# Hybrid layer: differential attention, memory cross-attention, gated linear recurrence, output projection

A Trainium2 kernel in Tile, and a series of changes to it. Each change is traced through the code, then its result is given.

The kernel normalizes and transposes the rows of `x` and `mem`, then projects `mem` in a loop of its own and `x` pair by pair in `project`, two chunks of 512 tokens at a time, and `mm3` multiplies operands that were split into high and low float32r parts. Event functions such as `ev_qk`, `ev_xa` and `ev_rg` evacuate PSUM with Scalar and Vector instructions, and `later` and `tick` defer the following stages of cross-attention and recurrence. Attention runs as generators: `s_steps` makes scores and weights, `t_steps` transposes them and multiplies by values, and paced pumps interleave these steps with the projection and with `out_proj`. Intermediate results go through the DRAM tiles `QD`, `VD`, `GD` and `YD`. Semaphores generated from the tracked reads and writes of each tile order the engines, and the slots of each tag limit how far work runs ahead.

## The inputs

The reference program's inputs, by name, type and shape:

~~~text
x: float32 [1, 2048, 1024]
mem: float32 [1, 256, 1024]
g_pre: float32 [1024]
g_mem: float32 [1024]
w_in: float32 [1024, 4096]
w_mem_kv: float32 [1024, 1024]
conv_w: float32 [4, 512]
conv_b: float32 [512]
w_rg_a: float32 [8, 64, 64]
b_rg_a: float32 [512]
w_rg_x: float32 [8, 64, 64]
b_rg_x: float32 [512]
lru_lambda: float32 [512]
lambda_q1: float32 [64]
lambda_k1: float32 [64]
lambda_q2: float32 [64]
lambda_k2: float32 [64]
g_subln: float32 [128]
w_out: float32 [1536, 1024]
g_post: float32 [1024]
~~~

## The kernel

This version passes the check below.

~~~python
import math
from contextlib import ExitStack
import concourse.bass as bass
import concourse.tile as tile
from concourse import mybir
from concourse._compat import with_exitstack
from concourse.masks import make_identity
F32 = mybir.dt.float32
F32R = mybir.dt.float32r
AF = mybir.ActivationFunctionType
ALU = mybir.AluOpType
AX = mybir.AxisListType
D = 1024
SEQ = 2048
KB = D // 128
CH = 512
NCH = SEQ // CH
NT = SEQ // 128
NMEM = 256
EPS = 1e-6
LAMBDA_INIT = 0.8 - 0.6 * math.exp(-0.3 * 0.0)
XA_SCALE = 128.0 ** -0.5
DA_SCALE = 0.125
NEG = -1e30
PAIRS = (
    [("qk", h, (8 + h, 12 + h)) for h in (0, 1)]
    + [("v", 0, (16, 17))]
    + [("qk", h, (8 + h, 12 + h)) for h in (2, 3)]
    + [("v", 1, (18, 19)), ("g", 0, (20, 21)), ("g", 1, (22, 23))]
    + [("xa", h, (28 + h, 24 + h)) for h in range(4)]
    + [("rg", b, (b, 4 + b)) for b in range(4)]
)
MEM_PAIRS = [(0, 1), (2, 3), (4, 5), (6, 7)]
V_GPRE, V_GMEM, V_CW, V_CB, V_BA, V_BX, V_LRU, V_SUB, V_N = 0, 8, 16, 32, 36, 40, 44, 48, 49
@with_exitstack
def hybrid_layer(
    ctx: ExitStack,
    tc: tile.TileContext,
    x: bass.AP,
    mem: bass.AP,
    w_in: bass.AP,
    w_mem: bass.AP,
    w_out: bass.AP,
    w_rg: bass.AP,
    vecs: bass.AP,
    lams: bass.AP,
    g_post: bass.AP,
    out: bass.AP,
):
    nc = tc.nc
    PS = bass.MemoryType.PSUM
    const = ctx.enter_context(tc.tile_pool(name="const", bufs=1))
    tiny = ctx.enter_context(tc.tile_pool(name="tiny", bufs=3))
    big = ctx.enter_context(tc.tile_pool(name="big", bufs=6))
    pe = ctx.enter_context(tc.tile_pool(name="pe", bufs=6))
    pw = ctx.enter_context(tc.tile_pool(name="pw", bufs=6))
    p4 = ctx.enter_context(tc.tile_pool(name="p4", bufs=8))
    pt_p = ctx.enter_context(tc.tile_pool(name="pt", bufs=2))
    praw = ctx.enter_context(tc.tile_pool(name="praw", bufs=3))
    p2 = ctx.enter_context(tc.tile_pool(name="p2", bufs=7))
    psM = ctx.enter_context(tc.tile_pool(name="psM", bufs=2, space=PS))
    psS = ctx.enter_context(tc.tile_pool(name="psS", bufs=3, space=PS))
    psO = ctx.enter_context(tc.tile_pool(name="psO", bufs=1, space=PS))
    psT = ctx.enter_context(tc.tile_pool(name="psT", bufs=2, space=PS))
    dr = ctx.enter_context(tc.tile_pool(name="dr", bufs=1, space=bass.MemoryType.DRAM))
    def f4(name, shape=(128, 1024), dt=F32, pool=p4):
        return pool.tile(list(shape), dt, tag="f4", name=name)
    def f2(name, shape=(128, 516), dt=F32):
        return p2.tile(list(shape), dt, tag="f2", name=name)
    def bigt(name, shape, dt=F32R):
        return big.tile(list(shape), dt, tag="big", name=name)
    def ps_m(name, shape=(128, 512)):
        return psM.tile(list(shape), F32, tag="M", name=name)
    def ps_s(name, shape=(128, 512)):
        return psS.tile(list(shape), F32, tag="S", name=name)
    def ps_o(name, shape=(128, 512)):
        return psO.tile(list(shape), F32, tag="O", name=name)
    def ps_t(name, shape=(128, 512)):
        return psT.tile(list(shape), F32, tag="T", name=name)
    def asf(ap):
        return ap.bitcast(F32)
    QD = [[[dr.tile([2, 128, CH], F32, name=f"QD{h}{w}{c}") for c in range(NCH)] for w in range(2)]
          for h in range(4)]
    VD = [[dr.tile([128, 2, 4, 128], F32, name=f"VD{h}{c}") for c in range(NCH)] for h in range(4)]
    GD = [[dr.tile([128, CH], F32, name=f"GD{h}{c}") for c in range(NCH)] for h in range(4)]
    YD = [[dr.tile([4, 128, 4, 128], F32, name=f"YD{g}{c}") for c in range(NCH)] for g in range(3)]
    ident = const.tile([128, 128], F32, name="ident")
    ones_r = const.tile([128, 128], F32R, name="ones_r")
    cmask = const.tile([128, 128], F32, name="cmask")
    vec = const.tile([128, V_N], F32, name="vec")
    lam_in = f2("lam_in", (128, 4, 64))
    lam_s = f2("lam_s", (128, 2, 64))
    sp = const.tile([128, 6, 4], F32, name="sp")
    nlam = const.tile([128, 1], F32, name="nlam")
    epsb = const.tile([128, 1], F32, name="epsb")
    nsp8 = const.tile([128, 4], F32, name="nsp8")
    nsp16 = const.tile([128, 4], F32, name="nsp16")
    gsub = const.tile([128, 1], F32, name="gsub")
    tinyb = const.tile([128, 1], F32, name="tinyb")
    nbias = const.tile([128, 8], F32, name="nbias")
    carry = const.tile([128, 4], F32, name="carry")
    halo = const.tile([128, 4, 3], F32, name="halo")
    def setup():
        nc.scalar.preload_act_table_set("natural_log_exp_and_others")
        nc.scalar.dma_start(vec, vecs)
        nc.scalar.dma_start(lam_in, lams.unsqueeze(0).to_broadcast([128, 4, 64]))
        make_identity(nc, ident)
        nc.gpsimd.memset(cmask, 0.0)
        nc.gpsimd.affine_select(
            out=cmask, in_=cmask, pattern=[[-1, 128]], compare_op=ALU.is_ge,
            fill=NEG, base=0, channel_multiplier=1)
        nc.vector.memset(epsb, EPS)
        nc.vector.memset(tinyb, 1e-37)
        nc.vector.tensor_scalar(ones_r, ident, 0.0, 1.0, op0=ALU.mult, op1=ALU.add)
    def setup2():
        s = lam_s
        d = sp[:, 0, 0:2]
        lv = lam_in.rearrange("p (a b) d -> p a b d", b=2)
        nc.vector.tensor_mul(s, lv[:, :, 0, :], lv[:, :, 1, :])
        nc.vector.tensor_reduce(out=d, in_=s, op=ALU.add, axis=AX.X)
        nc.scalar.activation(d, d, AF.Exp)
        nc.vector.tensor_sub(nlam, d[:, 1:2], d[:, 0:1])
        nc.vector.tensor_scalar_add(nlam, nlam, -LAMBDA_INIT)
        L = vec[:, V_LRU:V_LRU + 4]
        neg, ab, z, s1, s2, acc = (sp[:, i, :] for i in range(6))
        nc.vector.tensor_scalar_mul(neg, L, -1.0)
        nc.vector.tensor_max(ab, L, neg)
        nc.scalar.activation(z, ab, AF.Exp, scale=-1.0)
        nc.vector.tensor_scalar_add(s1, z, 2.0)
        nc.vector.reciprocal(s1, s1)
        nc.vector.tensor_mul(s1, s1, z)
        nc.vector.tensor_mul(s2, s1, s1)
        nc.vector.memset(acc, 2.0 / 15)
        for n in (13, 11, 9, 7, 5, 3, 1):
            nc.vector.tensor_mul(acc, acc, s2)
            nc.vector.tensor_scalar_add(acc, acc, 2.0 / n)
        nc.vector.tensor_mul(acc, acc, s1)
        nc.vector.tensor_scalar_max(neg, neg, 0.0)
        nc.vector.tensor_add(acc, acc, neg)
        nc.vector.tensor_scalar_mul(nsp8, acc, -8.0)
        nc.vector.tensor_scalar_mul(nsp16, acc, -16.0)
        nc.vector.tensor_scalar_mul(nbias, vec[:, V_BA:V_BA + 8], -1.0)
        nc.vector.tensor_scalar_mul(gsub, vec[:, V_SUB:V_SUB + 1], 1.0 - LAMBDA_INIT)
    clock = [0]
    pending = []
    def later(dt, fn):
        pending.append([clock[0] + dt, len(pending), fn])
    def tick():
        clock[0] += 1
        while True:
            due = [p for p in pending if p[0] <= clock[0]]
            if not due:
                return
            for p in due:
                pending.remove(p)
                p[2]()
    def flush():
        while pending:
            tick()
    def split_weight(raw, hi, lo):
        nc.vector.tensor_copy(hi, raw)
        nc.gpsimd.tensor_sub(lo, raw, asf(hi))
    def load_piece(src):
        raw = praw.tile([128, 512], F32, tag="raw", name="wraw")
        nc.sync.dma_start(raw, src)
        return raw
    def conv_piece(raw):
        w = f4("wp", (128, 2, 2, 256), F32R, pw)
        split_weight(raw, w[:, 0].rearrange("p a b -> p (a b)"), w[:, 1].rearrange("p a b -> p (a b)"))
        return w
    def mm3(o, wh, wl, xh, xl, first, last):
        nc.tensor.matmul(o, wh, xh, start=first, stop=False)
        nc.tensor.matmul(o, wl, xh, start=False, stop=False)
        nc.tensor.matmul(o, wh, xl, start=False, stop=last)
    def rsqrt_mean(r, ss, n):
        v = tiny.tile(list(r.shape), F32, tag="rsv", name="rsv")
        t = tiny.tile(list(r.shape), F32, tag="rst", name="rst")
        nc.gpsimd.tensor_scalar(v, ss, 1.0 / n, EPS, op0=ALU.mult, op1=ALU.add)
        nc.scalar.activation(r, v, AF.Ln)
        nc.scalar.activation(r, r, AF.Exp, scale=-0.5)
        nc.gpsimd.tensor_mul(t, r, r)
        nc.gpsimd.tensor_mul(t, t, v)
        nc.gpsimd.tensor_scalar(t, t, -0.5, 1.5, op0=ALU.mult, op1=ALU.add)
        nc.gpsimd.tensor_mul(r, r, t)
    def sigmoid(o, z, nb=0.0):
        nc.scalar.activation(o, z, AF.Exp, scale=-1.0, bias=nb)
        nc.scalar.activation(o, o, AF.Ln, bias=1.0)
        nc.scalar.activation(o, o, AF.Exp, scale=-1.0)
    def norm_rows(tiles):
        n = len(tiles)
        ss = tiny.tile([128, n], F32, tag="ss", name="ss")
        for i, p in enumerate(tiles):
            junk = f4("junk", pool=p4)
            nc.scalar.activation(junk, p, AF.Square, accum_out=ss[:, i:i + 1])
        yield
        r = tiny.tile([128, n], F32, tag="rs", name="rs")
        rsqrt_mean(r, ss, D)
        for i, p in enumerate(tiles):
            nc.vector.tensor_scalar_mul(p, p, r[:, i:i + 1])
        yield
    def transpose_norm(tiles, dst, gcol):
        n = len(tiles)
        for kb in range(KB):
            t = ps_t("xt", (128, n, 128))
            for i in range(n):
                nc.tensor.transpose(t[:, i, :], tiles[i][:, kb * 128:kb * 128 + 128], ident)
            tf = t.rearrange("p a b -> p (a b)")
            g = vec[:, gcol + kb:gcol + kb + 1]
            nc.scalar.activation(dst[0][:, kb, :], tf, AF.Copy, scale=g)
            nc.vector.scalar_tensor_tensor(dst[1][:, kb, :], tf, g, asf(dst[0][:, kb, :]),
                                           op0=ALU.mult, op1=ALU.subtract)
            yield
    def run(gen, n=None):
        k = 0
        for _ in gen:
            k += 1
            if n is not None and k >= n:
                return True
        return False
    def load_rows(src, n, name):
        ts = []
        for i in range(n):
            t = f4(name, pool=pe)
            nc.sync.dma_start(t, src[i * 128:(i + 1) * 128, :])
            ts.append(t)
        return ts
    def new_hnT(c):
        hnT[c] = [bigt(f"hnT{c}{l}", (128, KB, CH)) for l in range(2)]
    def prep_x(c, rows):
        yield from norm_rows(rows)
        yield from transpose_norm(rows, hnT[c], V_GPRE)
    hnT = {}
    setup()
    mrows = load_rows(mem, 2, "memx")
    mraw = [load_piece(w_mem[i]) for i in range(4)]
    new_hnT(0)
    xr0 = load_rows(x, 4, "xrow")
    mT = bigt("memT", (128, 2, KB, NMEM))
    memT = [mT[:, 0], mT[:, 1]]
    setup2()
    run(norm_rows(mrows))
    run(transpose_norm(mrows, memT, V_GMEM))
    kmh = f4("kmh", (128, 4, NMEM), F32R)
    kml = f4("kml", (128, 4, NMEM), F32R)
    vmh = f4("vmh", (128, 2, 512), F32R)
    vml = f4("vml", (128, 2, 512), F32R)
    gen0 = prep_x(0, xr0)
    wpc = [conv_piece(r) for r in mraw]
    nraw = []
    xr1 = None
    for p in range(4):
        for half in range(2):
            if p < 3:
                nraw.append(load_piece(w_mem[4 * (p + 1) + 2 * half]))
                nraw.append(load_piece(w_mem[4 * (p + 1) + 2 * half + 1]))
            else:
                nraw.append(load_piece(w_in[2 * half]))
                nraw.append(load_piece(w_in[2 * half + 1]))
            o = ps_m("kv", (128, 256))
            for kb in range(KB):
                w = wpc[kb // 2]
                if p < 2:
                    cs = slice(half * 128, half * 128 + 128)
                    mm3(o, w[:, 0, kb % 2, cs], w[:, 1, kb % 2, cs],
                        memT[0][:, kb, :], memT[1][:, kb, :], kb == 0, kb == KB - 1)
                else:
                    tk = slice(half * 128, half * 128 + 128)
                    mm3(o, memT[0][:, kb, tk], memT[1][:, kb, tk], w[:, 0, kb % 2, :], w[:, 1, kb % 2, :],
                        kb == 0, kb == KB - 1)
            if p < 2:
                hi, lo = kmh[:, 2 * p + half, :], kml[:, 2 * p + half, :]
            else:
                cs = slice((p - 2) * 256, (p - 2) * 256 + 256)
                hi, lo = vmh[:, half, cs], vml[:, half, cs]
            nc.scalar.copy(hi, o)
            nc.vector.tensor_sub(lo, o, asf(hi))
            if p == 1 and half == 0:
                xr1 = load_rows(x[512:1024, :], 4, "xrow")
            run(gen0, 2)
        wpc = [conv_piece(r) for r in nraw]
        nraw = []
    run(gen0)
    state = {}
    def ev_qk(h, c, which, o):
        t = f4("qkhl", (128, 2, CH), F32R)
        if which == 0:
            nc.scalar.activation(t[:, 0], o, AF.Copy, scale=DA_SCALE)
            nc.vector.scalar_tensor_tensor(t[:, 1], o, DA_SCALE, asf(t[:, 0]), op0=ALU.mult, op1=ALU.subtract)
        else:
            nc.scalar.copy(t[:, 0], o)
            nc.vector.tensor_sub(t[:, 1], o, asf(t[:, 0]))
        nc.sync.dma_start(QD[h][which][c].rearrange("l p t -> p l t"), asf(t))
    def ev_v(hp, c, half, o):
        t = f4("vhl", (128, 2, 2, 2, 128), F32R)
        ov = o.rearrange("p (t h d) -> p h t d", t=2, h=2)
        for hh in range(2):
            nc.scalar.copy(t[:, 0, hh], ov[:, hh])
            nc.vector.tensor_sub(t[:, 1, hh], ov[:, hh], asf(t[:, 0, hh]))
        for hh in range(2):
            nc.sync.dma_start(VD[2 * hp + hh][c][:, :, 2 * half:2 * half + 2, :], asf(t[:, :, hh]))
    def ev_g(hp, c, half, o):
        t = f2("gs", (128, CH))
        sigmoid(t, o)
        nc.vector.tensor_mul(t, o, t)
        nc.sync.dma_start(GD[2 * hp + half][c], t)
    def store_y(g, k, c, y):
        nc.sync.dma_start(YD[g][c][:, :, k, :].rearrange("t p k -> p t k"),
                          y.rearrange("p (t k) -> p t k", k=128))
    def ev_xa(h, c, which, o):
        if which == 0:
            sg = f2("xag", (128, CH))
            sigmoid(sg, o)
            nc.vector.tensor_mul(sg, o, sg)
            state["xag"] = sg
            return
        sg = state.pop("xag")
        q = f4("xaq", (128, 2, CH), F32R)
        nc.scalar.copy(q[:, 0], o)
        nc.vector.tensor_sub(q[:, 1], o, asf(q[:, 0]))
        later(1, lambda: xa_s(h, c, q, sg))
    def xa_s(h, c, q, sg):
        P = f4("xap", (128, 4, 256))
        nm = tiny.tile([128, 4], F32, tag="xam", name="xam")
        l = tiny.tile([128, 4], F32, tag="xal", name="xal")
        for j in range(2):
            s = ps_s("xas", (128, 2, 256))
            for b in range(2):
                i = 2 * j + b
                ts = slice(i * 128, i * 128 + 128)
                mm3(s[:, b, :], q[:, 0, ts], q[:, 1, ts], kmh[:, h, :], kml[:, h, :], True, True)
            js = slice(2 * j, 2 * j + 2)
            nc.vector.tensor_reduce(out=nm[:, js], in_=s, op=ALU.max, axis=AX.X)
            nc.vector.tensor_scalar_mul(nm[:, js], nm[:, js], -XA_SCALE)
            for b in range(2):
                i = 2 * j + b
                nc.scalar.activation(P[:, i, :], s[:, b, :], AF.Exp, scale=XA_SCALE,
                                     bias=nm[:, i:i + 1], accum_out=l[:, i:i + 1])
        nc.vector.reciprocal(l, l)
        for i in range(4):
            nc.gpsimd.tensor_scalar(P[:, i, :], P[:, i, :], l[:, i:i + 1], 1.0, op0=ALU.mult, op1=ALU.mult)
        later(1, lambda: xa_t(h, c, P, sg))
    def xa_t(h, c, P, sg):
        pt = []
        for m in range(2):
            t = ps_t("xat")
            for i in range(4):
                nc.tensor.transpose(t[:, i * 128:(i + 1) * 128], P[:, i, m * 128:(m + 1) * 128], ident)
            hl = f4("xapt", (128, 2, CH), F32R)
            hi, lo = hl[:, 0, :], hl[:, 1, :]
            nc.scalar.copy(hi, t)
            nc.vector.tensor_sub(lo, t, asf(hi))
            pt.append((hi, lo))
        later(1, lambda: xa_v(h, c, pt, sg))
    def xa_v(h, c, pt, sg):
        o = ps_s("xao")
        es = slice(h * 128, h * 128 + 128)
        for m in range(2):
            mm3(o, vmh[:, m, es], vml[:, m, es], pt[m][0], pt[m][1], m == 0, m == 1)
        nc.vector.tensor_mul(sg, o, sg)
        store_y(2, h, c, sg)
    def rg_weights():
        raw = f4("rgraw", (128, 1024))
        nc.sync.dma_start(raw, w_rg)
        state["rgh"] = f4("rgh", (128, 4, 2, 128), F32R)
        state["rgl"] = f4("rgl", (128, 4, 2, 128), F32R)
        split_weight(raw, state["rgh"].rearrange("p a b c -> p (a b c)"),
                     state["rgl"].rearrange("p a b c -> p (a b c)"))
    def ev_rg(b, c, which, o):
        if which == 0:
            xr = f2("xr")
            if c == 0:
                nc.gpsimd.memset(xr[:, 0:3], 0.0)
            else:
                nc.gpsimd.tensor_copy(xr[:, 0:3], halo[:, b, :])
            nc.scalar.copy(xr[:, 3:515], o)
            if c < NCH - 1:
                nc.gpsimd.tensor_copy(halo[:, b, :], xr[:, 512:515])
            xc = f2("xc")
            cw = V_CW + 4 * b
            nc.vector.tensor_scalar(xc[:, 0:CH], xr[:, 0:CH], vec[:, cw:cw + 1], vec[:, V_CB + b:V_CB + b + 1],
                                    op0=ALU.mult, op1=ALU.add)
            for k in range(1, 4):
                nc.vector.scalar_tensor_tensor(xc[:, 0:CH], xr[:, k:k + CH], vec[:, cw + k:cw + k + 1],
                                               xc[:, 0:CH], op0=ALU.mult, op1=ALU.add)
            xh = f4("xchl", (128, 2, CH), F32R)
            nc.vector.tensor_copy(xh[:, 0], xc[:, 0:CH])
            nc.gpsimd.tensor_sub(xh[:, 1], xc[:, 0:CH], asf(xh[:, 0]))
            state["xc"] = xc, xh
            return
        xc, xh = state.pop("xc")
        gs = f2("rgg", (128, CH))
        sigmoid(gs, o)
        nc.vector.tensor_mul(gs, o, gs)
        later(1, lambda: rg_gates(b, c, xc, xh, gs))
    def rg_gates(b, c, xc, xh, gs):
        ri = f4("ri", (128, 2, CH))
        for g in range(2):
            o = ps_s("rgo")
            mm3(o, state["rgh"][:, b, g, :], state["rgl"][:, b, g, :], xh[:, 0], xh[:, 1], True, True)
            sigmoid(ri[:, g, :], o, nbias[:, 4 * g + b:4 * g + b + 1])
        r, i = ri[:, 0, :], ri[:, 1, :]
        a = f2("rga", (128, CH))
        nc.scalar.activation(a, r, AF.Exp, scale=nsp8[:, b:b + 1])
        nc.scalar.activation(r, r, AF.Exp, scale=nsp16[:, b:b + 1])
        nc.gpsimd.tensor_mul(i, i, xc[:, 0:CH])
        nc.vector.tensor_scalar(r, r, 1.0, 1.0, op0=ALU.min, op1=ALU.subtract)
        nc.scalar.activation(r, r, AF.Ln, scale=-1.0, bias=tinyb)
        nc.scalar.activation(r, r, AF.Exp, scale=0.5)
        nc.gpsimd.tensor_mul(i, i, r)
        nc.vector.tensor_tensor_scan(r, a, i, 0.0 if c == 0 else carry[:, b:b + 1], op0=ALU.mult, op1=ALU.add)
        if c < NCH - 1:
            nc.gpsimd.tensor_copy(carry[:, b:b + 1], r[:, CH - 1:CH])
        nc.vector.tensor_mul(gs, r, gs)
        store_y(0, b, c, gs)
    def load_kv(h, n, small):
        ks, vs = [], []
        for i in range(n):
            if small:
                ks.append(f4("k2", (128, 2, CH), F32R, pw if i < 3 else p4))
                vs.append(f4("v2", (128, 2, 4, 128), F32R, pw if i < 3 else p4))
            else:
                if i % 2 == 0:
                    t = bigt("kv", (128, 4, 1024))
                ks.append(t[:, i % 2, :].rearrange("p (c t) -> p c t", c=2))
                vs.append(t[:, 2 + i % 2, :].rearrange("p (l t e) -> p l t e", l=2, t=4))
        for i in range(n):
            for l in range(2):
                nc.sync.dma_start(asf(ks[i][l * 64:(l + 1) * 64]),
                                  QD[h][1][i][l].rearrange("(c r) t -> r c t", c=2))
            nc.sync.dma_start(asf(vs[i]), VD[h][i])
        return ks, vs
    def load_q2(h, qb):
        t = f2("q2", (128, 2, 2, 128), F32R)
        cs = slice((qb % 4) * 128, (qb % 4) * 128 + 128)
        for ab in range(2):
            for l in range(2):
                rows = slice(64 * (l ^ ab), 64 * (l ^ ab) + 64)
                nc.sync.dma_start(asf(t[rows, ab]),
                                  QD[h][0][qb // 4][l, :, cs].rearrange("(c r) t -> r c t", c=2))
        return t
    def s_steps(h, pr, ks, res):
        for b in range(2):
            qb = 2 * pr + b
            q2 = load_q2(h, qb)
            kend = (qb + 1) * 128
            nk = (kend + 511) // 512
            nm = tiny.tile([128, 2, nk], F32, tag="nm", name="nm")
            l = tiny.tile([128, 2, nk], F32, tag="l", name="l")
            e = {}
            for kc in range(nk):
                w = min(512, kend - 512 * kc)
                for c in range(2):
                    s = ps_s("s")
                    for ab in range(2):
                        nc.tensor.matmul(s[:, 0:w], q2[:, ab, c, :], ks[kc][:, c, 0:w], start=ab == 0, stop=ab == 1)
                    if kc == nk - 1:
                        nc.vector.tensor_add(s[:, w - 128:w], s[:, w - 128:w], cmask)
                    nc.vector.tensor_reduce(out=nm[:, c, kc:kc + 1], in_=s[:, 0:w], op=ALU.max, axis=AX.X, negate=True)
                    if kc % 2 == 0:
                        e[kc // 2, c] = f4("e", pool=pe)
                    k0 = (kc % 2) * 512
                    nc.scalar.activation(e[kc // 2, c][:, k0:k0 + w], s[:, 0:w], AF.Exp, bias=nm[:, c, kc:kc + 1],
                                         accum_out=l[:, c, kc:kc + 1])
                    yield
            f = tiny.tile([128, 2, nk], F32, tag="f", name="f")
            if nk == 1:
                nc.vector.reciprocal(f, l)
                nc.vector.tensor_mul(f[:, 1, :], f[:, 1, :], nlam)
            else:
                m = tiny.tile([128, 2, 1], F32, tag="m", name="m")
                r = tiny.tile([128, 2, 1], F32, tag="r", name="r")
                nc.vector.tensor_reduce(out=m, in_=nm, op=ALU.min, axis=AX.X)
                nc.vector.tensor_sub(f, m.to_broadcast([128, 2, nk]), nm)
                nc.scalar.activation(f, f, AF.Exp)
                nc.vector.tensor_mul(l, l, f)
                nc.vector.tensor_reduce(out=r, in_=l, op=ALU.add, axis=AX.X)
                nc.vector.reciprocal(r, r)
                nc.vector.tensor_mul(r[:, 1, :], r[:, 1, :], nlam)
                nc.vector.tensor_mul(f, f, r.to_broadcast([128, 2, nk]))
            for kc in range(nk):
                w = min(512, kend - 512 * kc)
                k0 = (kc % 2) * 512
                e1, e2 = (e[kc // 2, c][:, k0:k0 + w] for c in range(2))
                nc.gpsimd.tensor_scalar(e2, e2, f[:, 1, kc:kc + 1], 1.0, op0=ALU.mult, op1=ALU.mult)
                nc.vector.scalar_tensor_tensor(e1, e1, f[:, 0, kc:kc + 1], e2, op0=ALU.mult, op1=ALU.add)
            res[b] = [e[u, 0] for u in range((nk + 1) // 2)]
    def t_steps(h, pr, vs, P):
        o = ps_o("o", (128, 256))
        prev = None
        def pv(kp, hi, lo):
            for k in range(2):
                kb = 2 * kp + k
                last = kb == 2 * pr + 1
                cs = slice(k * 256, k * 256 + (128 if last else 256))
                ot = o[:, 128:256] if last else o
                v = vs[kb // 4]
                mm3(ot, v[:, 0, kb % 4, :], v[:, 1, kb % 4, :], hi[:, cs], lo[:, cs], kb == 0, last)
        for kp in range(pr + 1):
            t = ps_t("pt")
            hl = pt_p.tile([128, 2, 512], F32R, tag="pt", name="pthl")
            hi, lo = hl[:, 0, :], hl[:, 1, :]
            n = 0
            for k in range(2):
                kb = 2 * kp + k
                ks = slice((kb % 8) * 128, (kb % 8) * 128 + 128)
                for b in range(2):
                    if kb <= 2 * pr + b:
                        nc.tensor.transpose(t[:, n:n + 128], P[b][kb // 8][:, ks], ident)
                        n += 128
            nc.scalar.copy(hi[:, 0:n], t[:, 0:n])
            nc.vector.tensor_sub(lo[:, 0:n], t[:, 0:n], asf(hi[:, 0:n]))
            if prev is not None:
                pv(*prev)
            prev = kp, hi, lo
            yield
        pv(*prev)
        A = f2("oa", (128, 2, 256))
        gt = f2("gt", (128, 256))
        c, j = divmod(pr, 2)
        nc.sync.dma_start(gt, GD[h][c][:, j * 256:j * 256 + 256])
        nc.scalar.copy(A[:, 0, :], o)
        nc.gpsimd.tensor_mul(A[:, 1, :], A[:, 0, :], A[:, 0, :])
        B = f2("sq", (128, 2, 256), F32R)
        nc.scalar.copy(B[:, 0, :], A[:, 1, :])
        nc.gpsimd.tensor_sub(B[:, 1, :], A[:, 1, :], asf(B[:, 0, :]))
        nc.gpsimd.tensor_mul(A[:, 0, :], A[:, 0, :], gt)
        yield
        s = ps_t("ss", (128, 256))
        nc.tensor.matmul(s, ones_r, B[:, 0, :], start=True, stop=False)
        nc.tensor.matmul(s, ones_r, B[:, 1, :], start=False, stop=True)
        r = A[:, 1, :]
        nc.scalar.activation(r, s, AF.Ln, scale=1.0 / 128, bias=epsb)
        nc.scalar.activation(r, r, AF.Exp, scale=-0.5)
        nc.vector.scalar_tensor_tensor(r, A[:, 0, :], gsub, r, op0=ALU.mult, op1=ALU.mult)
        nc.sync.dma_start(YD[1][c][2 * j:2 * j + 2, :, h, :].rearrange("t p k -> p t k"),
                          r.rearrange("p (t k) -> p t k", k=128))
        yield
    kvt = {}
    def get_kv(h, part):
        if (h, part) not in kvt:
            kvt.clear()
            kvt[h, part] = load_kv(h, 2 if part == 0 else 4, part == 1 and h >= 2)
        return kvt[h, part]
    def attention(jobs):
        def n_s(pr):
            return sum(2 * ((2 * pr + b) // 4 + 1) for b in range(2))
        def start(h, pr):
            ks, vs = get_kv(h, pr // 4)
            res = {}
            return s_steps(h, pr, ks, res), t_steps(h, pr, vs, res)
        T = None
        for i, (h, pr) in enumerate(jobs):
            if T is None:
                S, T = start(h, pr)
                for _ in S:
                    yield
            nt = pr + 3
            nj = jobs[i + 1] if i + 1 < len(jobs) else None
            if nj is None or (nj[0] != h and nj[1] == 4 and nj[0] != 2):
                S, T2, ns = iter(()), None, 0
            else:
                S, T2 = start(*nj)
                ns = n_s(nj[1])
            k = 0
            for j, _ in enumerate(T):
                yield
                while k < (j + 1) * ns // nt:
                    run(S, 1)
                    k += 1
                    yield
            run(S)
            T = T2
    def count_steps(jobs):
        return sum(sum(2 * ((2 * pr + b) // 4 + 1) for b in range(2)) + pr + 3 for _, pr in jobs)
    def paced(gen, n_steps, n_calls):
        st = [0, 0]
        def call():
            st[0] += 1
            want = st[0] * n_steps // n_calls
            run(gen, want - st[1]) if want > st[1] else None
            st[1] = max(want, st[1])
        return call
    def project(chunks, pieces, next_w, pump, hooks):
        npair = len(PAIRS)
        for p, (kind, idx, cols) in enumerate(PAIRS):
            if kind == "rg" and "rgh" not in state:
                rg_weights()
            raws, nxt = [], []
            def src(i):
                if p + 1 < npair:
                    return w_in[4 * (p + 1) + i]
                return None if next_w is None else next_w[i]
            more = src(0) is not None
            for u in range(4):
                c, half = chunks[u // 2], u % 2
                hook = hooks.get((p, u))
                if hook is not None:
                    hook()
                o = ps_m("ip")
                hh, hl = hnT[c]
                steps = []
                for kb in range(KB):
                    w = pieces[kb // 2]
                    if kind == "v":
                        for t in range(2):
                            tk = slice((2 * half + t) * 128, (2 * half + t + 1) * 128)
                            ot = o[:, t * 256:(t + 1) * 256]
                            steps.append((t, kb, ot, hh[:, kb, tk], hl[:, kb, tk], w[:, 0, kb % 2, :],
                                          w[:, 1, kb % 2, :]))
                    else:
                        cs = slice(half * 128, half * 128 + 128)
                        steps.append((0, kb, o, w[:, 0, kb % 2, cs], w[:, 1, kb % 2, cs], hh[:, kb, :], hl[:, kb, :]))
                steps.sort(key=lambda s: s[:2])
                for i, (_, kb, ot, wh, wl, xh, xl) in enumerate(steps):
                    mm3(ot, wh, wl, xh, xl, kb == 0, kb == KB - 1)
                    if (i + 1) % (len(steps) // 2) == 0:
                        pump()
                {"qk": ev_qk, "v": ev_v, "g": ev_g, "xa": ev_xa, "rg": ev_rg}[kind](idx, c, half, o)
                if more:
                    if u < 2:
                        raws += [load_piece(src(2 * u)), load_piece(src(2 * u + 1))]
                    if u in (1, 2):
                        nxt.append(conv_piece(raws[u - 1]))
                tick()
            if more:
                nxt += [conv_piece(raws[2]), conv_piece(raws[3])]
            pieces = nxt
        return pieces
    gens = []
    def pump_prep():
        if gens:
            if not run(gens[0], 2):
                gens.pop(0)
    def start_prep(c, rows):
        def go():
            new_hnT(c)
            gens.append(prep_x(c, rows() if callable(rows) else rows))
        return go
    xr3 = []
    hooksA = {
        (0, 0): start_prep(1, xr1),
        (2, 0): start_prep(2, lambda: load_rows(x[1024:1536, :], 4, "xrow")),
        (5, 0): lambda: xr3.extend(load_rows(x[1536:2048, :], 4, "xrow")),
    }
    pieces = project((0, 1), wpc, [w_in[i] for i in range(4)], pump_prep, hooksA)
    new_hnT(3)
    gens.append(prep_x(3, xr3))
    jobsB = [(h, pr) for h in range(4) for pr in range(4)] + [(h, pr) for h in (0, 1) for pr in range(4, 8)]
    jobsC = [(h, pr) for h in (2, 3) for pr in range(4, 8)]
    att = attention(jobsB + jobsC)
    pumpB = paced(att, count_steps(jobsB), 128)
    run(gens.pop())
    project((2, 3), pieces, None, pumpB, {})
    flush()
    wout = {}
    def load_wout(grp):
        t = [bigt("wout", (128, 4, D)) for _ in range(2)]
        for kb in range(4):
            for j in range(2):
                cs = slice(j * 512, (j + 1) * 512)
                split_weight(load_piece(w_out[4 * grp + kb, :, cs]), t[0][:, kb, cs], t[1][:, kb, cs])
        wout[grp] = t
    load_wout(0)
    load_wout(2)
    load_wout(1)
    gp = f4("gp")
    nc.sync.dma_start(gp, g_post.unsqueeze(0).to_broadcast([128, D]))
    def y_granule(tt, grp):
        raw = praw.tile([128, 512], F32, tag="raw", name="yraw")
        nc.sync.dma_start(raw, YD[grp][tt // 4][tt % 4])
        g = f4("yg", (128, 2, 4, 128), F32R)
        hi, lo = g[:, 0].rearrange("p a b -> p (a b)"), g[:, 1].rearrange("p a b -> p (a b)")
        nc.scalar.copy(hi, raw)
        nc.gpsimd.tensor_sub(lo, raw, asf(hi))
        return g
    grans = {}
    def out_proj(tts):
        for tt in tts:
            res = f4("res")
            ss = tiny.tile([128, 2], F32, tag="oss", name="oss")
            gs = {g: grans.pop((tt, g)) if (tt, g) in grans else y_granule(tt, g) for g in (0, 2, 1)}
            for half in range(2):
                cs = slice(half * 512, half * 512 + 512)
                o = ps_m("po")
                for gi, grp in enumerate((0, 2, 1)):
                    g, wt = gs[grp], wout[grp]
                    for kb in range(4):
                        mm3(o, g[:, 0, kb, :], g[:, 1, kb, :], wt[0][:, kb, cs], wt[1][:, kb, cs],
                            gi == 0 and kb == 0, gi == 2 and kb == 3)
                        if kb % 2 == 1:
                            yield
                    if half == 1 and tt + 1 in tts:
                        grans[tt + 1, grp] = y_granule(tt + 1, grp)
                nc.vector.tensor_copy(res[:, cs], o)
                junk = f2("junk", (128, 512))
                nc.scalar.activation(junk, o, AF.Square, accum_out=ss[:, half:half + 1])
            r = tiny.tile([128, 1], F32, tag="r3", name="r3")
            xt = f4("xres")
            nc.sync.dma_start(xt, x[tt * 128:(tt + 1) * 128, :])
            nc.gpsimd.tensor_add(ss[:, 0:1], ss[:, 0:1], ss[:, 1:2])
            rsqrt_mean(r, ss[:, 0:1], D)
            nc.vector.scalar_tensor_tensor(res, res, r, gp, op0=ALU.mult, op1=ALU.mult)
            nc.gpsimd.tensor_add(xt, xt, res)
            nc.sync.dma_start(out[tt * 128:(tt + 1) * 128, :], xt)
    pumpC = paced(att, count_steps(jobsC), 8 * 12)
    for _ in out_proj(range(0, 8)):
        pumpC()
    run(att)
    for _ in out_proj(range(8, 16)):
        pass
def kernel(**inputs):
    import numpy as _np
    import concourse.bacc as _bacc
    import concourse.tile as _tile
    from concourse import mybir as _mybir
    from concourse.bass_utils import run_bass_kernel_spmd as _run
    a = {k: _np.asarray(v) for k, v in inputs.items()}
    def pieces(w, pairs):
        w = w.reshape(4, 2, 128, -1, 128)
        return _np.stack([
            w[:, :, :, list(p), :].transpose(0, 2, 1, 3, 4).reshape(4, 128, 512) for p in pairs
        ]).reshape(-1, 128, 512)
    def cols(v, n):
        return v.reshape(n, 128).T
    w_rg = _np.zeros((128, 4, 2, 128), _np.float32)
    for g, w in enumerate((a["w_rg_a"], a["w_rg_x"])):
        for b in range(4):
            for hh in range(2):
                s = slice(64 * hh, 64 * hh + 64)
                w_rg[s, b, g, s] = w[2 * b + hh]
    vecs = _np.concatenate([
        cols(a["g_pre"], 8), cols(a["g_mem"], 8),
        a["conv_w"].reshape(4, 4, 128).transpose(2, 1, 0).reshape(128, 16),
        cols(a["conv_b"], 4), cols(a["b_rg_a"], 4), cols(a["b_rg_x"], 4),
        cols(a["lru_lambda"], 4), cols(a["g_subln"], 1)], axis=1)
    lams = _np.stack([a["lambda_q1"], a["lambda_k1"], a["lambda_q2"], a["lambda_k2"]])
    feeds = [
        ("x", a["x"].reshape(SEQ, D)),
        ("mem", a["mem"].reshape(NMEM, D)),
        ("w_in", pieces(a["w_in"], [p[2] for p in PAIRS])),
        ("w_mem", pieces(a["w_mem_kv"], MEM_PAIRS)),
        ("w_out", a["w_out"].reshape(12, 128, D)),
        ("w_rg", w_rg.reshape(128, 1024)),
        ("vecs", vecs),
        ("lams", lams),
        ("g_post", a["g_post"]),
    ]
    nc = _bacc.Bacc("TRN2", target_bir_lowering=False, num_devices=1)
    arrays, args = {}, []
    for name, v in feeds:
        v = _np.ascontiguousarray(v)
        arrays[f"in_{name}_dram"] = v
        args.append(nc.dram_tensor(f"in_{name}_dram", v.shape, _mybir.dt.from_np(v.dtype),
                                   kind="ExternalInput").ap())
    args.append(nc.dram_tensor("out_0_dram", (SEQ, D), _mybir.dt.from_np(_np.dtype("float32")),
                               kind="ExternalOutput").ap())
    with _tile.TileContext(nc) as tc:
        hybrid_layer(tc, *args)
    r = _run(nc, [arrays], core_ids=[0])
    return r.results[0]["out_0_dram"].reshape(1, SEQ, D)
~~~

## The check

Each version is built for the chip and then run in the instruction-level simulator with its race detector on. The run must end, and the outputs must be finite and agree with the reference within bounds. A version can fail by a data race (a PSUM bank conflict among them), a semaphore race, a deadlock, NaN or inf, wrong values, a read of memory that it has not written, or a refusal by the build. The simulator fills memory that was never written with NaN and refuses most reads of bytes that still belong to an earlier tile. Tile gives a tile its slot at its first write; tiles of one tag take their slots in the order in which the code first writes them, while other ready work may be reordered; a deadlock over slots is found when the kernel is built.

## Change 1, to the kernel above

~~~diff
--- before.py
+++ after.py
@@ -309,8 +309,7 @@
     def ev_xa(h, c, which, o):
         if which == 0:
             sg = f2("xag", (128, CH))
-            sigmoid(sg, o)
-            nc.vector.tensor_mul(sg, o, sg)
+            nc.scalar.activation(sg, o, AF.Silu)
             state["xag"] = sg
             return
         sg = state.pop("xag")
@@ -389,7 +388,7 @@
             return
         xc, xh = state.pop("xc")
         gs = f2("rgg", (128, CH))
-        sigmoid(gs, o)
+        nc.scalar.activation(gs, o, AF.Sigmoid)
         nc.vector.tensor_mul(gs, o, gs)
         later(1, lambda: rg_gates(b, c, xc, xh, gs))
     def rg_gates(b, c, xc, xh, gs):
~~~

The change computes the `ev_xa` gate with one `AF.Silu` activation and the `ev_rg` gate with one `AF.Sigmoid` activation followed by the existing multiply. Two things are to be checked: whether `sg` and `gs` still hold z times sigmoid(z) when `xa_v` and `rg_gates` read them, and whether each activation runs with a table set containing its function although `setup` preloads `natural_log_exp_and_others`.

In `ev_xa`, Scalar reads the PSUM tile `o` and writes all 512 columns of `sg`. The old chain formed exp(-z), then ln(1 + exp(-z)), then the exponential of its negative, which is sigmoid(z), and Vector multiplied by z. `AF.Silu` writes that product at once. `xa_v` reads it in `nc.vector.tensor_mul(sg, o, sg)`, and the tracked dependency makes Vector wait for the Scalar write. In `ev_rg`, `AF.Sigmoid` leaves the factor in `gs`, and `nc.vector.tensor_mul(gs, o, gs)` still supplies z before `later(1, lambda: rg_gates(b, c, xc, xh, gs))` passes it on. Both tiles hold z times sigmoid(z).

The preload makes one set active at the start and binds no later activation to it. The Trainium skill, page "ScalarE: Activation LUTs", states that a pass of the compiler back end puts a load before every activation that needs one. The kernel uses `Exp`, `Ln`, `Square`, `Copy`, `Silu` and `Sigmoid`: six functions, so even one set each stays within the eight backing slots. Switching costs time and leaves the values correct.

Verdict: it passes the check.

Result: the version passed the check.

## Change 2, to the kernel above

~~~diff
--- before.py
+++ after.py
@@ -300,8 +300,7 @@
             nc.sync.dma_start(VD[2 * hp + hh][c][:, :, 2 * half:2 * half + 2, :], asf(t[:, :, hh]))
     def ev_g(hp, c, half, o):
         t = f2("gs", (128, CH))
-        sigmoid(t, o)
-        nc.vector.tensor_mul(t, o, t)
+        nc.scalar.activation(t, o, AF.Silu)
         nc.sync.dma_start(GD[2 * hp + half][c], t)
     def store_y(g, k, c, y):
         nc.sync.dma_start(YD[g][c][:, :, k, :].rearrange("t p k -> p t k"),
~~~

The change replaces the `sigmoid` chain and the Vector multiply in `ev_g` with a single `AF.Silu` activation from PSUM into `t`. Two things are to be checked: whether `AF.Silu` has its table set active despite the preload of `natural_log_exp_and_others`, and whether the DMA into `GD` waits for the Scalar write of `t` and stores the same gate values that `t_steps` expects.

`setup` preloads `natural_log_exp_and_others`, and `ev_g` now asks for `AF.Silu`. The active tables are replaced by a table load in the Scalar stream, and such a load is placed before every activation that needs one. The `Exp` and `Ln` activations that follow receive theirs in the same way. With `Square`, `Copy` and `Silu` the kernel uses five functions, fewer than the eight backing slots. The preload therefore fixes only the first set.

`t` is a [128, 512] tile, and the activation writes all of it from the PSUM tile `o`. The next line, `nc.sync.dma_start(GD[2 * hp + half][c], t)`, reads `t`, so its tracked writer is now the Scalar activation and the DMA waits on that instruction's completion. The old value was z · exp(-ln(1 + exp(-z))), which is z · sigmoid(z), the definition of `Silu`. `t_steps` loads 256 columns of `GD[h][c]` into `gt`, ordered behind the store through the DRAM tile, and multiplies `A[:, 0, :]` by them. The stored gate is the one it expects.

Verdict: it passes the check.

Result: the version passed the check.

## Change 3, on top of change 1

~~~diff
--- before.py
+++ after.py
@@ -96,12 +96,9 @@
     nsp8 = const.tile([128, 4], F32, name="nsp8")
     nsp16 = const.tile([128, 4], F32, name="nsp16")
     gsub = const.tile([128, 1], F32, name="gsub")
-    tinyb = const.tile([128, 1], F32, name="tinyb")
-    nbias = const.tile([128, 8], F32, name="nbias")
     carry = const.tile([128, 4], F32, name="carry")
     halo = const.tile([128, 4, 3], F32, name="halo")
     def setup():
-        nc.scalar.preload_act_table_set("natural_log_exp_and_others")
         nc.scalar.dma_start(vec, vecs)
         nc.scalar.dma_start(lam_in, lams.unsqueeze(0).to_broadcast([128, 4, 64]))
         make_identity(nc, ident)
@@ -110,7 +107,6 @@
             out=cmask, in_=cmask, pattern=[[-1, 128]], compare_op=ALU.is_ge,
             fill=NEG, base=0, channel_multiplier=1)
         nc.vector.memset(epsb, EPS)
-        nc.vector.memset(tinyb, 1e-37)
         nc.vector.tensor_scalar(ones_r, ident, 0.0, 1.0, op0=ALU.mult, op1=ALU.add)
     def setup2():
         s = lam_s
@@ -139,7 +135,6 @@
         nc.vector.tensor_add(acc, acc, neg)
         nc.vector.tensor_scalar_mul(nsp8, acc, -8.0)
         nc.vector.tensor_scalar_mul(nsp16, acc, -16.0)
-        nc.vector.tensor_scalar_mul(nbias, vec[:, V_BA:V_BA + 8], -1.0)
         nc.vector.tensor_scalar_mul(gsub, vec[:, V_SUB:V_SUB + 1], 1.0 - LAMBDA_INIT)
     clock = [0]
     pending = []
@@ -172,38 +167,35 @@
         nc.tensor.matmul(o, wh, xh, start=first, stop=False)
         nc.tensor.matmul(o, wl, xh, start=False, stop=False)
         nc.tensor.matmul(o, wh, xl, start=False, stop=last)
-    def rsqrt_mean(r, ss, n):
-        v = tiny.tile(list(r.shape), F32, tag="rsv", name="rsv")
-        t = tiny.tile(list(r.shape), F32, tag="rst", name="rst")
-        nc.gpsimd.tensor_scalar(v, ss, 1.0 / n, EPS, op0=ALU.mult, op1=ALU.add)
-        nc.scalar.activation(r, v, AF.Ln)
-        nc.scalar.activation(r, r, AF.Exp, scale=-0.5)
-        nc.gpsimd.tensor_mul(t, r, r)
-        nc.gpsimd.tensor_mul(t, t, v)
-        nc.gpsimd.tensor_scalar(t, t, -0.5, 1.5, op0=ALU.mult, op1=ALU.add)
-        nc.gpsimd.tensor_mul(r, r, t)
-    def sigmoid(o, z, nb=0.0):
-        nc.scalar.activation(o, z, AF.Exp, scale=-1.0, bias=nb)
-        nc.scalar.activation(o, o, AF.Ln, bias=1.0)
-        nc.scalar.activation(o, o, AF.Exp, scale=-1.0)
     def norm_rows(tiles):
         n = len(tiles)
-        ss = tiny.tile([128, n], F32, tag="ss", name="ss")
-        for i, p in enumerate(tiles):
-            junk = f4("junk", pool=p4)
-            nc.scalar.activation(junk, p, AF.Square, accum_out=ss[:, i:i + 1])
+        parts = len(tiles[0])
+        ss = tiny.tile([128, n * parts], F32, tag="ss", name="ss")
+        for i, ps in enumerate(tiles):
+            for j, p in enumerate(ps):
+                junk = f4("junk")
+                nc.scalar.activation(junk[:, :p.shape[1]], p, AF.Square,
+                                     accum_out=ss[:, i * parts + j:i * parts + j + 1])
         yield
-        r = tiny.tile([128, n], F32, tag="rs", name="rs")
-        rsqrt_mean(r, ss, D)
-        for i, p in enumerate(tiles):
-            nc.vector.tensor_scalar_mul(p, p, r[:, i:i + 1])
+        r = tiny.tile([128, n], F32, tag="rst", name="rst")
+        if parts > 1:
+            nc.vector.tensor_reduce(out=r, in_=ss.rearrange("p (a b) -> p a b", b=parts), op=ALU.add, axis=AX.X)
+        else:
+            nc.vector.tensor_copy(r, ss)
+        nc.scalar.activation(r, r, AF.Sqrt, scale=1.0 / D, bias=epsb)
+        nc.vector.reciprocal(r, r)
+        for i, ps in enumerate(tiles):
+            for p in ps:
+                nc.vector.tensor_scalar_mul(p, p, r[:, i:i + 1])
         yield
     def transpose_norm(tiles, dst, gcol):
         n = len(tiles)
+        half = tiles[0][0].shape[1]
         for kb in range(KB):
             t = ps_t("xt", (128, n, 128))
+            j, off = divmod(kb * 128, half)
             for i in range(n):
-                nc.tensor.transpose(t[:, i, :], tiles[i][:, kb * 128:kb * 128 + 128], ident)
+                nc.tensor.transpose(t[:, i, :], tiles[i][j][:, off:off + 128], ident)
             tf = t.rearrange("p a b -> p (a b)")
             g = vec[:, gcol + kb:gcol + kb + 1]
             nc.scalar.activation(dst[0][:, kb, :], tf, AF.Copy, scale=g)
@@ -220,9 +212,9 @@
     def load_rows(src, n, name):
         ts = []
         for i in range(n):
-            t = f4(name, pool=pe)
+            t = f4(name)
             nc.sync.dma_start(t, src[i * 128:(i + 1) * 128, :])
-            ts.append(t)
+            ts.append([t])
         return ts
     def new_hnT(c):
         hnT[c] = [bigt(f"hnT{c}{l}", (128, KB, CH)) for l in range(2)]
@@ -300,8 +292,7 @@
             nc.sync.dma_start(VD[2 * hp + hh][c][:, :, 2 * half:2 * half + 2, :], asf(t[:, :, hh]))
     def ev_g(hp, c, half, o):
         t = f2("gs", (128, CH))
-        sigmoid(t, o)
-        nc.vector.tensor_mul(t, o, t)
+        nc.scalar.activation(t, o, AF.Silu)
         nc.sync.dma_start(GD[2 * hp + half][c], t)
     def store_y(g, k, c, y):
         nc.sync.dma_start(YD[g][c][:, :, k, :].rearrange("t p k -> p t k"),
@@ -396,15 +387,15 @@
         for g in range(2):
             o = ps_s("rgo")
             mm3(o, state["rgh"][:, b, g, :], state["rgl"][:, b, g, :], xh[:, 0], xh[:, 1], True, True)
-            sigmoid(ri[:, g, :], o, nbias[:, 4 * g + b:4 * g + b + 1])
+            bc = (V_BA, V_BX)[g] + b
+            nc.scalar.activation(ri[:, g, :], o, AF.Sigmoid, bias=vec[:, bc:bc + 1])
         r, i = ri[:, 0, :], ri[:, 1, :]
         a = f2("rga", (128, CH))
         nc.scalar.activation(a, r, AF.Exp, scale=nsp8[:, b:b + 1])
         nc.scalar.activation(r, r, AF.Exp, scale=nsp16[:, b:b + 1])
         nc.gpsimd.tensor_mul(i, i, xc[:, 0:CH])
         nc.vector.tensor_scalar(r, r, 1.0, 1.0, op0=ALU.min, op1=ALU.subtract)
-        nc.scalar.activation(r, r, AF.Ln, scale=-1.0, bias=tinyb)
-        nc.scalar.activation(r, r, AF.Exp, scale=0.5)
+        nc.scalar.activation(r, r, AF.Sqrt, scale=-1.0)
         nc.gpsimd.tensor_mul(i, i, r)
         nc.vector.tensor_tensor_scan(r, a, i, 0.0 if c == 0 else carry[:, b:b + 1], op0=ALU.mult, op1=ALU.add)
         if c < NCH - 1:
@@ -696,8 +687,9 @@
             r = tiny.tile([128, 1], F32, tag="r3", name="r3")
             xt = f4("xres")
             nc.sync.dma_start(xt, x[tt * 128:(tt + 1) * 128, :])
-            nc.gpsimd.tensor_add(ss[:, 0:1], ss[:, 0:1], ss[:, 1:2])
-            rsqrt_mean(r, ss[:, 0:1], D)
+            nc.vector.tensor_add(r, ss[:, 0:1], ss[:, 1:2])
+            nc.scalar.activation(r, r, AF.Sqrt, scale=1.0 / D, bias=epsb)
+            nc.vector.reciprocal(r, r)
             nc.vector.scalar_tensor_tensor(res, res, r, gp, op0=ALU.mult, op1=ALU.mult)
             nc.gpsimd.tensor_add(xt, xt, res)
             nc.sync.dma_start(out[tt * 128:(tt + 1) * 128, :], xt)
~~~

The change moves the remaining gates and the norms of `norm_rows` and `out_proj` to `Silu`, `Sigmoid` and `Sqrt`, removes their helpers and the table preload, and makes `load_rows` allocate from `p4` as one-element lists. Two things are to be checked: whether the eight `f4` slots of `p4` suffice for the row tiles, `junk` and `kmh`, `kml`, `vmh`, `vml` together, and whether the `Sqrt` in `rg_gates` receives only non-negative arguments without `tinyb`.

`load_rows` now calls `f4(name)`, so rows share the eight `f4` slots of `p4`. `kmh`, `kml`, `vmh` and `vml` take four, and `xa_s` and `xa_v` read them for every chunk. `xr1`, loaded at `if p == 1 and half == 0:`, takes four more once `xr0` has been transposed. That is 4 + 4 = 8.

The first `pump_prep` of `project` enters `norm_rows` for `xr1`, whose `AF.Square` writes `junk`, a ninth tile. The rows are released after `transpose_norm`. It reads them scaled by `nc.vector.tensor_scalar_mul(p, p, r[:, i:i + 1])`, where `r` comes from `ss` and `ss` from that same `AF.Square`. The four memory tiles await, among others, chunk 1's `xa_s` and `xa_v`, which need a `q` projected from `hnT[1]`, which the same transposes fill. Every holder waits for `junk`, and `junk` waits for a holder.

In `rg_gates`, `op0=ALU.min` caps the value at 1.0 and the subtraction makes it at most 0. With `scale=-1.0` the `Sqrt` argument is non-negative, so that place holds.

Verdict: it deadlocks.

Result: the version deadlocked.

~~~text
DeadlockException: Deadlock detected!
Tile junk_714 (needed by I-715, InstActivation from kernel.py::177) is waiting for a slot of tag 'f4' of pool 'p4' (bufs=8); all of that tag's slots are held by kmh_305, kml_306, vmh_307, vml_308, xrow_457, xrow_459, xrow_461, xrow_463.
Tile wp_903 (needed by I-904, InstTensorCopy from kernel.py::156) is waiting for a slot of tag 'f4' of pool 'pw' (bufs=6); all of that tag's slots are held by wp_686, wp_689, wp_692, wp_695, wp_825, wp_871.
Tile wraw_940 (needed by I-941, InstDMACopy from kernel.py::160) is waiting for a slot of tag 'raw' of pool 'praw' (bufs=3); all of that tag's slots are held by wraw_821, wraw_823, wraw_938.
If the tiles on a line above must be live at the same time, raise bufs= for their tag or give some of them another tag.
  line 748, in kernel: with _tile.TileContext(nc) as tc:
~~~

## Change 4, to the kernel above

~~~diff
--- before.py
+++ after.py
@@ -755,6 +755,7 @@
     args.append(nc.dram_tensor("out_0_dram", (SEQ, D), _mybir.dt.from_np(_np.dtype("float32")),
                                kind="ExternalOutput").ap())
     with _tile.TileContext(nc) as tc:
-        hybrid_layer(tc, *args)
+        with tc.manual_schedule(engines={mybir.EngineType.PE}):
+            hybrid_layer(tc, *args)
     r = _run(nc, [arrays], core_ids=[0])
     return r.results[0]["out_0_dram"].reshape(1, SEQ, D)
~~~

The change wraps the call to `hybrid_layer` in `tc.manual_schedule` for the PE engine, so that Tensor instructions keep the order in which the code writes them. Two things are to be checked: whether the `k2` tiles in `pw` can be loaded before the matmuls of `s_steps` that read them, and whether the first `out_proj` matmuls can get their `wout` and `yg` operands without any `pv` matmul written later.

Head 2's `k2` and `v2` loads are written in the last projection pair, while its four pieces hold four of the six `pw` slots. Two slots serve `i` = 0. The matmuls on `ks[1]` follow blocks `kb` 0 to 3 of `u` = 3, and those on `ks[2]` follow blocks 4 to 7. Each half frees two pieces, so this place holds for head 2.

`wout` groups 0 and 2 hold four of six `big` slots and group 1's high half a fifth. Head 1's second `kv` tile holds the sixth: `pumpB` ends inside `T` of job (1, 7), with `pv` for `kp` = 4 to 7 still to be written. Group 1's `lo` has no slot, so `nc.gpsimd.tensor_sub(lo, raw, asf(hi))` waits and three pieces fill `praw`.

`yraw` shares tag `raw` and is first written after all eight pieces of `load_wout(1)`, so `yg` is not produced. The first `mm3` of `out_proj` waits for it. The remaining `pv` matmuls are written in `pumpC`, behind that `mm3` in PE order, so `kv` is never released.

Verdict: it deadlocks.

Result: the version deadlocked.

~~~text
DeadlockException: Deadlock detected!
Tile wout_11224 (needed by I-11228, InstTensorTensor from kernel.py::162) is waiting for a slot of tag 'big' of pool 'big' (bufs=6); all of that tag's slots are held by kv_9316, wout_11155, wout_11156, wout_11189, wout_11190, wout_11223.
Tile wraw_11237 (needed by I-11238, InstDMACopy from kernel.py::165) is waiting for a slot of tag 'raw' of pool 'praw' (bufs=3); all of that tag's slots are held by wraw_11225, wraw_11229, wraw_11233.
Tile k2_12718 (needed by I-12726, InstDMACopy from kernel.py::428) is waiting for a slot of tag 'f4' of pool 'pw' (bufs=6); all of that tag's slots are held by k2_10955, k2_10957, k2_10959, v2_10956, v2_10958, v2_10960.
If the tiles on a line above must be live at the same time, raise bufs= for their tag or give some of them another tag.
[cut]
~~~

## Change 5, to the kernel above

~~~diff
--- before.py
+++ after.py
@@ -397,7 +397,8 @@
         for g in range(2):
             o = ps_s("rgo")
             mm3(o, state["rgh"][:, b, g, :], state["rgl"][:, b, g, :], xh[:, 0], xh[:, 1], True, True)
-            sigmoid(ri[:, g, :], o, nbias[:, 4 * g + b:4 * g + b + 1])
+            bc = (V_BA, V_BX)[g] + b
+            nc.scalar.activation(ri[:, g, :], o, AF.Sigmoid, bias=vec[:, bc:bc + 1])
         r, i = ri[:, 0, :], ri[:, 1, :]
         a = f2("rga", (128, CH))
         nc.scalar.activation(a, r, AF.Exp, scale=nsp8[:, b:b + 1])
~~~

The change replaces the `sigmoid` chain on the two gates in `rg_gates` with one `AF.Sigmoid` activation whose bias comes directly from `vec`. Two things are to be checked: whether column `bc` of `vec` carries, in position and sign, the bias that `nbias` supplied to the negated form, and whether the table set is switched correctly between this `Sigmoid` and the `Exp` and `Ln` activations that follow on `ri`.

`vecs` concatenates 8 + 8 + 16 + 4 columns before `b_rg_a`, which occupies 36 to 39, and `b_rg_x` occupies 40 to 43. These are `V_BA` and `V_BX`. `nbias` was the negative of columns 36 to 43, read at `4 * g + b`, that is column 36 + 4g + b. The new `bc` is 36 + b for `g` = 0 and 40 + b for `g` = 1: the same column. The old chain began with exp(-o + nbias) = exp(-(o + bias)) and ended at sigmoid(o + bias). An activation computes func(scale · in + bias), so `Sigmoid` with the positive column gives that value.

The two `Sigmoid` activations write `ri`. After them `nc.scalar.activation(a, r, AF.Exp, scale=nsp8[:, b:b + 1])` reads `r`, which is `ri[:, 0, :]`, and the tracked dependency orders it after the write. A table load is placed before every activation that needs one, so a load stands where the stream passes from `Sigmoid` to `Exp` and `Ln`. Each function runs with its own table.

Verdict: it passes the check.

Result: the version passed the check.

## Change 6, on top of change 1

~~~diff
--- before.py
+++ after.py
@@ -101,7 +101,6 @@
     carry = const.tile([128, 4], F32, name="carry")
     halo = const.tile([128, 4, 3], F32, name="halo")
     def setup():
-        nc.scalar.preload_act_table_set("natural_log_exp_and_others")
         nc.scalar.dma_start(vec, vecs)
         nc.scalar.dma_start(lam_in, lams.unsqueeze(0).to_broadcast([128, 4, 64]))
         make_identity(nc, ident)
@@ -110,7 +109,6 @@
             out=cmask, in_=cmask, pattern=[[-1, 128]], compare_op=ALU.is_ge,
             fill=NEG, base=0, channel_multiplier=1)
         nc.vector.memset(epsb, EPS)
-        nc.vector.memset(tinyb, 1e-37)
         nc.vector.tensor_scalar(ones_r, ident, 0.0, 1.0, op0=ALU.mult, op1=ALU.add)
     def setup2():
         s = lam_s
@@ -139,7 +137,6 @@
         nc.vector.tensor_add(acc, acc, neg)
         nc.vector.tensor_scalar_mul(nsp8, acc, -8.0)
         nc.vector.tensor_scalar_mul(nsp16, acc, -16.0)
-        nc.vector.tensor_scalar_mul(nbias, vec[:, V_BA:V_BA + 8], -1.0)
         nc.vector.tensor_scalar_mul(gsub, vec[:, V_SUB:V_SUB + 1], 1.0 - LAMBDA_INIT)
     clock = [0]
     pending = []
@@ -172,38 +169,35 @@
         nc.tensor.matmul(o, wh, xh, start=first, stop=False)
         nc.tensor.matmul(o, wl, xh, start=False, stop=False)
         nc.tensor.matmul(o, wh, xl, start=False, stop=last)
-    def rsqrt_mean(r, ss, n):
-        v = tiny.tile(list(r.shape), F32, tag="rsv", name="rsv")
-        t = tiny.tile(list(r.shape), F32, tag="rst", name="rst")
-        nc.gpsimd.tensor_scalar(v, ss, 1.0 / n, EPS, op0=ALU.mult, op1=ALU.add)
-        nc.scalar.activation(r, v, AF.Ln)
-        nc.scalar.activation(r, r, AF.Exp, scale=-0.5)
-        nc.gpsimd.tensor_mul(t, r, r)
-        nc.gpsimd.tensor_mul(t, t, v)
-        nc.gpsimd.tensor_scalar(t, t, -0.5, 1.5, op0=ALU.mult, op1=ALU.add)
-        nc.gpsimd.tensor_mul(r, r, t)
-    def sigmoid(o, z, nb=0.0):
-        nc.scalar.activation(o, z, AF.Exp, scale=-1.0, bias=nb)
-        nc.scalar.activation(o, o, AF.Ln, bias=1.0)
-        nc.scalar.activation(o, o, AF.Exp, scale=-1.0)
     def norm_rows(tiles):
         n = len(tiles)
-        ss = tiny.tile([128, n], F32, tag="ss", name="ss")
-        for i, p in enumerate(tiles):
-            junk = f4("junk", pool=p4)
-            nc.scalar.activation(junk, p, AF.Square, accum_out=ss[:, i:i + 1])
+        parts = len(tiles[0])
+        ss = tiny.tile([128, n * parts], F32, tag="ss", name="ss")
+        for i, ps in enumerate(tiles):
+            for j, p in enumerate(ps):
+                junk = f4("junk", pool=p4)
+                nc.scalar.activation(junk[:, :p.shape[1]], p, AF.Square,
+                                     accum_out=ss[:, i * parts + j:i * parts + j + 1])
         yield
-        r = tiny.tile([128, n], F32, tag="rs", name="rs")
-        rsqrt_mean(r, ss, D)
-        for i, p in enumerate(tiles):
-            nc.vector.tensor_scalar_mul(p, p, r[:, i:i + 1])
+        r = tiny.tile([128, n], F32, tag="rst", name="rst")
+        if parts > 1:
+            nc.vector.tensor_reduce(out=r, in_=ss.rearrange("p (a b) -> p a b", b=parts), op=ALU.add, axis=AX.X)
+        else:
+            nc.vector.tensor_copy(r, ss)
+        nc.scalar.activation(r, r, AF.Sqrt, scale=1.0 / D, bias=epsb)
+        nc.vector.reciprocal(r, r)
+        for i, ps in enumerate(tiles):
+            for p in ps:
+                nc.vector.tensor_scalar_mul(p, p, r[:, i:i + 1])
         yield
     def transpose_norm(tiles, dst, gcol):
         n = len(tiles)
+        half = tiles[0][0].shape[1]
         for kb in range(KB):
             t = ps_t("xt", (128, n, 128))
+            j, off = divmod(kb * 128, half)
             for i in range(n):
-                nc.tensor.transpose(t[:, i, :], tiles[i][:, kb * 128:kb * 128 + 128], ident)
+                nc.tensor.transpose(t[:, i, :], tiles[i][j][:, off:off + 128], ident)
             tf = t.rearrange("p a b -> p (a b)")
             g = vec[:, gcol + kb:gcol + kb + 1]
             nc.scalar.activation(dst[0][:, kb, :], tf, AF.Copy, scale=g)
@@ -222,7 +216,7 @@
         for i in range(n):
             t = f4(name, pool=pe)
             nc.sync.dma_start(t, src[i * 128:(i + 1) * 128, :])
-            ts.append(t)
+            ts.append([t])
         return ts
     def new_hnT(c):
         hnT[c] = [bigt(f"hnT{c}{l}", (128, KB, CH)) for l in range(2)]
@@ -300,8 +294,7 @@
             nc.sync.dma_start(VD[2 * hp + hh][c][:, :, 2 * half:2 * half + 2, :], asf(t[:, :, hh]))
     def ev_g(hp, c, half, o):
         t = f2("gs", (128, CH))
-        sigmoid(t, o)
-        nc.vector.tensor_mul(t, o, t)
+        nc.scalar.activation(t, o, AF.Silu)
         nc.sync.dma_start(GD[2 * hp + half][c], t)
     def store_y(g, k, c, y):
         nc.sync.dma_start(YD[g][c][:, :, k, :].rearrange("t p k -> p t k"),
@@ -396,15 +389,15 @@
         for g in range(2):
             o = ps_s("rgo")
             mm3(o, state["rgh"][:, b, g, :], state["rgl"][:, b, g, :], xh[:, 0], xh[:, 1], True, True)
-            sigmoid(ri[:, g, :], o, nbias[:, 4 * g + b:4 * g + b + 1])
+            bc = (V_BA, V_BX)[g] + b
+            nc.scalar.activation(ri[:, g, :], o, AF.Sigmoid, bias=vec[:, bc:bc + 1])
         r, i = ri[:, 0, :], ri[:, 1, :]
         a = f2("rga", (128, CH))
         nc.scalar.activation(a, r, AF.Exp, scale=nsp8[:, b:b + 1])
         nc.scalar.activation(r, r, AF.Exp, scale=nsp16[:, b:b + 1])
         nc.gpsimd.tensor_mul(i, i, xc[:, 0:CH])
         nc.vector.tensor_scalar(r, r, 1.0, 1.0, op0=ALU.min, op1=ALU.subtract)
-        nc.scalar.activation(r, r, AF.Ln, scale=-1.0, bias=tinyb)
-        nc.scalar.activation(r, r, AF.Exp, scale=0.5)
+        nc.scalar.activation(r, r, AF.Sqrt, scale=-1.0)
         nc.gpsimd.tensor_mul(i, i, r)
         nc.vector.tensor_tensor_scan(r, a, i, 0.0 if c == 0 else carry[:, b:b + 1], op0=ALU.mult, op1=ALU.add)
         if c < NCH - 1:
@@ -696,8 +689,9 @@
             r = tiny.tile([128, 1], F32, tag="r3", name="r3")
             xt = f4("xres")
             nc.sync.dma_start(xt, x[tt * 128:(tt + 1) * 128, :])
-            nc.gpsimd.tensor_add(ss[:, 0:1], ss[:, 0:1], ss[:, 1:2])
-            rsqrt_mean(r, ss[:, 0:1], D)
+            nc.vector.tensor_add(r, ss[:, 0:1], ss[:, 1:2])
+            nc.scalar.activation(r, r, AF.Sqrt, scale=1.0 / D, bias=epsb)
+            nc.vector.reciprocal(r, r)
             nc.vector.scalar_tensor_tensor(res, res, r, gp, op0=ALU.mult, op1=ALU.mult)
             nc.gpsimd.tensor_add(xt, xt, res)
             nc.sync.dma_start(out[tt * 128:(tt + 1) * 128, :], xt)
~~~

The change moves the remaining gates and the norms of `norm_rows` and `out_proj` to `Silu`, `Sigmoid` and `Sqrt`, removes their helpers, the writes of `tinyb` and `nbias` and the table preload, and makes row tiles one-element lists still allocated from `pe`. Two things are to be checked: whether every user of `load_rows`, `rsqrt_mean`, `sigmoid`, `nbias` and `tinyb` has been adapted, and whether the `Sqrt` and `reciprocal` chains yield finite values matching the former formulas within bounds.

`load_rows` now appends `[t]`. `norm_rows` takes `parts = len(tiles[0])`, which is 1, and loops over the inner list. `transpose_norm` has `half` = 1024, so `divmod(kb * 128, half)` gives `j` = 0 and `off` = `kb * 128` for all eight blocks. `mrows`, `xr0`, `xr1`, the callable rows and `xr3` all pass through these two functions. The two callers of `rsqrt_mean`, `norm_rows` and `out_proj`, have their own `Sqrt` chains. `sigmoid` is gone from `ev_g` and `rg_gates`, and the version it starts from had already replaced it in `ev_xa` and `ev_rg`. The tiles `nbias` and `tinyb` stay declared, but they lose their readers together with their writers.

The norm forms sqrt(ss / 1024 + 1e-6) through `epsb`, at least 1e-3, so `reciprocal` is finite and equals the former root formula. In `rg_gates`, min with 1.0, minus 1.0, times -1.0 is non-negative, and its `Sqrt` replaces exp(0.5 · ln). The Trainium skill, page "ScalarE: Activation LUTs", gives 58 ULP as the largest measured `sqrt` error over [1,2), a relative error of about 7e-6. The kernel now uses seven functions, within the limit of eight sets, and the table loads placed before the activations that need them serve them without the preload.

Verdict: it passes the check.

Result: the version passed the check.

## Change 7, to the kernel above

~~~diff
--- before.py
+++ after.py
@@ -404,8 +404,7 @@
         nc.scalar.activation(r, r, AF.Exp, scale=nsp16[:, b:b + 1])
         nc.gpsimd.tensor_mul(i, i, xc[:, 0:CH])
         nc.vector.tensor_scalar(r, r, 1.0, 1.0, op0=ALU.min, op1=ALU.subtract)
-        nc.scalar.activation(r, r, AF.Ln, scale=-1.0, bias=tinyb)
-        nc.scalar.activation(r, r, AF.Exp, scale=0.5)
+        nc.scalar.activation(r, r, AF.Sqrt, scale=-1.0)
         nc.gpsimd.tensor_mul(i, i, r)
         nc.vector.tensor_tensor_scan(r, a, i, 0.0 if c == 0 else carry[:, b:b + 1], op0=ALU.mult, op1=ALU.add)
         if c < NCH - 1:
@@ -697,8 +696,9 @@
             r = tiny.tile([128, 1], F32, tag="r3", name="r3")
             xt = f4("xres")
             nc.sync.dma_start(xt, x[tt * 128:(tt + 1) * 128, :])
-            nc.gpsimd.tensor_add(ss[:, 0:1], ss[:, 0:1], ss[:, 1:2])
-            rsqrt_mean(r, ss[:, 0:1], D)
+            nc.vector.tensor_add(r, ss[:, 0:1], ss[:, 1:2])
+            nc.scalar.activation(r, r, AF.Sqrt, scale=1.0 / D, bias=epsb)
+            nc.vector.reciprocal(r, r)
             nc.vector.scalar_tensor_tensor(res, res, r, gp, op0=ALU.mult, op1=ALU.mult)
             nc.gpsimd.tensor_add(xt, xt, res)
             nc.sync.dma_start(out[tt * 128:(tt + 1) * 128, :], xt)
~~~

The change takes the square root in `rg_gates` with `AF.Sqrt`, and computes the final norm in `out_proj` with a Vector add, `AF.Sqrt` and `reciprocal`. Two things are to be checked: whether the value passed to `Sqrt` in `rg_gates` is never negative after `scale=-1.0`, and whether `r` in `out_proj` equals the reciprocal root of the mean square plus `EPS`, using both columns of `ss`, within bounds.

In `rg_gates`, `nc.vector.tensor_scalar(r, r, 1.0, 1.0, op0=ALU.min, op1=ALU.subtract)` caps the decay square at 1.0 and then subtracts 1.0. The result is at most 0, exactly 0 at the cap, and `scale=-1.0` makes the argument of `Sqrt` 0 or positive. The old pair gave exp(0.5 · ln(1 - a² + 1e-37)); `tinyb` served to keep the logarithm off zero, and a root has a value at zero. The next reader, `nc.gpsimd.tensor_mul(i, i, r)`, follows through the dependency on `r`.

In `out_proj`, each half writes its own column through `accum_out=ss[:, half:half + 1]`. `nc.vector.tensor_add(r, ss[:, 0:1], ss[:, 1:2])` reads both, so it waits for both Scalar writes. `Sqrt` with `scale=1.0 / D` and `bias=epsb` gives sqrt(ss / 1024 + 1e-6), at least 1e-3, and `reciprocal` gives a finite inverse. `rsqrt_mean` computed the same quantity with one refinement step; the tabulated root has measured errors of tens of ULP, so `r` agrees closely. `res` is then scaled by `r` as before.

Verdict: it passes the check.

Result: the version passed the check.
